# A change to a kernel

A Trainium2 kernel in raw Bass. Each change is traced through the code before it is run; then its result is given, and at the end why.

## The inputs

From the reference program:

~~~python
D_MODEL = 1024
BATCH = 1
SEQ = 512
DEPTH = 1
CONV_CH = D_MODEL
CONV_K = 31
HEAD_DIM = 128
N_HEADS = D_MODEL // HEAD_DIM
DELTA_W = N_HEADS * HEAD_DIM
SHORT_CONV = 5
N_DIR = 2
CHUNK = 64
D_FF = -(-8 * D_MODEL // (3 * 256)) * 256
PLE_DIM = 256
NORM_EPS = 1e-6
LN_EPS = 1e-5
IN_SIZES = (CONV_CH, CONV_CH, DELTA_W, DELTA_W, DELTA_W, DELTA_W,
            N_DIR * N_HEADS, N_DIR * N_HEADS, D_MODEL, D_MODEL)
IN_TOTAL = sum(IN_SIZES)
POOL_WINDOWS = (2, 4, 8, 16)
POOL_WIDTH = D_MODEL // 2
POOL_GROUP = POOL_WIDTH // len(POOL_WINDOWS)
HEAD_DIM_2 = 64
N_HEADS_2 = (D_MODEL // 2) // HEAD_DIM_2
N_KV_HEADS = 2
ATTN_WIDTH = N_HEADS_2 * HEAD_DIM_2
KV_WIDTH = N_KV_HEADS * HEAD_DIM_2
WINDOW = 128
BLOCK = 128
ROPE_THETA = 500000.0
ROT_DIM = HEAD_DIM_2 // 4
MIX_WIDTH = POOL_WIDTH + ATTN_WIDTH
IN_WIDTH = POOL_WIDTH + ATTN_WIDTH + 2 * KV_WIDTH
D_FF_2 = 2816
EPS = 1e-6
NEG_INF = -1e30
_drawn_inputs = setup_inputs
def setup_inputs(seed=0):
    out = dict(first_inputs(seed))
    for name, value in second_inputs(seed + 1).items():
        if name != "x":
            out[name + "_2"] = value
    return out
def setup_inputs(seed=0):
    import zlib
    import numpy as np
    out = dict(_drawn_inputs(seed))
    spreads = {}
    factors = {'conv_dw_b': 5.456,
     'conv_ln_b': 8.0,
     'delta_norm_g': 3.019,
     'g_pl': 5.85,
     'sinks_2': 5.755,
     'ffn2_post_2': 3.535}
    for name, (base, spread) in spreads.items():
        noise = np.random.default_rng([zlib.crc32(name.encode()), seed]).standard_normal(out[name].shape)
        drawn = base * np.exp(spread * noise) if base else spread * noise
        out[name] = __import__('jax').numpy.asarray(drawn.astype(out[name].dtype))
    for name, factor in factors.items():
        out[name] = (out[name] * factor).astype(out[name].dtype)
    return out
~~~

## The kernel

This version passes the check below. Parts that the changes do not touch are left out, as marked.

~~~python
import numpy as np
import concourse.bass as bass
from concourse import mybir
from contextlib import ExitStack
F32 = mybir.dt.float32
F32R = mybir.dt.float32r
ALU = mybir.AluOpType
ACT = mybir.ActivationFunctionType
P = 128
T = 512
D = 1024
KT = D // P
FT = 2816 // P
KH = FT // 2
H = 8
HH = 4
NC = T // P
CK = 31
CP = CK // 2
SK = 5
SP_ = SK // 2
W64 = 64
LEVELS = 6
PT_ = 4
HD2 = 64
NB = T // P
ROT = HD2 // 4
THETA = 500000.0
POOL_W = (2, 4, 8, 16)
NEG = -1e30
EPS = 1e-6
LN_EPS = 1e-5
VEC = ["g_mix", "conv_b", "ln_g", "ln_b", "g_ffn", "g_pl", "g_plp", "g_final",
       "ffn1_pre", "ffn1_post", "mix_pre", "mix_post", "ffn2_pre", "ffn2_post"]
NV = len(VEC) + CK
C_ID, C_ONE, C_TRI, C_LVL, C_I64 = 0, P, 2 * P, 4 * P, 4 * P + 2 * LEVELS * W64
C_END = C_I64 + W64
# ... lines 38 to 45 left out
    for lv in range(LEVELS):
# ... lines 47 to 55 left out
def mixer_table():
    perm = np.zeros((P, P), np.float32)
    for h in range(0, P, HD2):
        for d in range(ROT // 2):
            perm[h + d + ROT // 2, h + d] = -1.0
            perm[h + d, h + d + ROT // 2] = 1.0
    q, k = np.arange(P)[:, None], np.arange(2 * P)[None, :]
    band = np.where((k > q) & (k <= q + P), 0.0, NEG)
    t = np.arange(16)
    edge = np.concatenate([1.0 / np.minimum(t + 1, w) for w in POOL_W])
    return np.concatenate([perm, band, np.broadcast_to(edge, (P, 64))], 1).astype(np.float32)
class Units:
    def __init__(self):
        self.src, self.cols, self.at = [], [], {}
    def add(self, name, src, cols):
        self.at[name] = len(self.src)
        self.src.append(src)
        self.cols.append(cols)
class Outs:
    def __init__(self):
        self.reader, self.at = [], {}
    def add(self, name, reader):
        self.at[name] = len(self.reader)
        self.reader.append(reader)
    def count(self, o):
        return self.reader[:o + 1].count(self.reader[o])
def build(nc, a, out):
    ctx = ExitStack()
    with ctx:
        sems = {}
        def S(name):
            if name not in sems:
                sems[name] = ctx.enter_context(nc.semaphore(name))
            return sems[name]
        ALL = 212832
        base = [nc.sbuf_base + (-nc.sbuf_base) % 32]
        first = base[0]
        def at(name, cols, dtype=F32, offset=None, shape=None):
            if offset is None:
                offset = base[0]
                base[0] += cols * 4 + (-cols * 4) % 32
            assert offset + cols * 4 <= first + ALL, (name, offset + cols * 4 - first - ALL)
            return nc.alloc_sbuf_tensor_at(name, shape or [P, cols], dtype, offset=offset)
        UC = KH * P
# ... lines 100 to 102 left out
        A_OFF = base[0]
        a_hi = at("a_hi", KT * T, F32R, shape=[P, KT, T])
        a_lo = at("a_lo", KT * T, F32R, shape=[P, KT, T])
        X_OFF = base[0]
# ... lines 107 to 117 left out
        R_OFF = base[0]
# ... lines 119 to 121 left out
        id64 = consts[:, C_I64:C_I64 + W64]
        def v(name, t):
            return vec[:, t, VEC.index(name):VEC.index(name) + 1]
        base[0] = R_OFF
        PAD = T + 2 * CP
# ... lines 127 to 133 left out
        gat = at("gat", 6 * 64, shape=[P, 6, NC, 16])
        D_OFF = base[0]
        J = 2 * HH
        en = at("en", J * P, shape=[P, J, P])
        et = at("et", J * P, shape=[P, J, P])
        lc = at("lc", J * W64, shape=[P, J, W64])
        ls = at("ls", 2 * J * W64, shape=[P, 2, J, W64])
        tb = at("tb", J * W64, shape=[P, J, W64])
        ub = at("ub", J * W64, shape=[P, J, W64])
# ... lines 143 to 147 left out
        qd = at("qd", J * P, shape=[P, J, P])
# ... lines 149 to 169 left out
        PW = 16
# ... lines 171 to 174 left out
        Q_OFF = base[0]
# ... lines 176 to 190 left out
        pg = ctx.enter_context(nc.psum_tensor("pg", [P, 2, T], F32))
        pA = ctx.enter_context(nc.psum_tensor("pA", [P, J, P], F32))
        pB = ctx.enter_context(nc.psum_tensor("pB", [P, J, P], F32))
        pC = ctx.enter_context(nc.psum_tensor("pC", [P, J, P], F32))
        c0 = pC[:, 0:HH, :].rearrange("p (j a) b -> p (j a b)", a=1).rearrange("p (j c) -> p j c", c=W64)
        c1 = pC[:, HH:J, :].rearrange("p (j a) b -> p (j a b)", a=1).rearrange("p (j c) -> p j c", c=W64)
        spill_g = nc.dram_tensor("spill_g", [16, P, T], F32, kind="Internal").ap()
        spill_z = nc.dram_tensor("spill_z", [H, P, T], F32, kind="Internal").ap()
        spill_p = nc.dram_tensor("spill_p", [KT, P, T], F32, kind="Internal").ap()
        U = Units()
# ... lines 201 to 206 left out
        def qkv_units(half):
            for h in range(HH * half, HH * half + HH):
                for i in range(3):
                    U.add(("qkv", 3 * h + i), a["w_in"][(2 + i) * KT + h], KT * P)
# ... lines 211 to 219 left out
        def ffn_units(f):
            for m in range(FT):
                U.add(("fg" + f, m), a["w_gu" + f][m], KT * P)
                U.add(("fu" + f, m), a["w_gu" + f][FT + m], KT * P)
            for m in range(KT):
                for i in range(2):
                    U.add(("fd" + f, 2 * m + i), a["w_dn" + f][m, i], KH * P)
        MIX = [("mk", 0), ("mv", 0), ("mq", 0), ("mq", 1), ("mq", 2), ("mu", 3), ("mq", 3),
               ("mu", 2), ("mu", 1), ("mu", 0)]
        MFILL = MIX[5:]
        COL = {"mu": 0, "mq": 4, "mk": 8, "mv": 9}
# ... lines 231 to 234 left out
        for key in MIX:
# ... lines 236 to 239 left out
        N_UNITS = len(U.src)
        O = Outs()
        AUX = {}
        def aux(key, reader):
            O.add(key, reader)
            AUX[key] = len(AUX)
# ... lines 246 to 287 left out
        def ffn_outs(f, nu):
            for m in range(FT):
                O.add(("fg" + f, m), "D")
                if m == 0:
                    aux(("n", nu), "A")
                O.add(("fu" + f, m), "D")
            for m in range(KT):
                O.add(("fd" + f, m), "D" if f == "0" else "A")
# ... lines 296 to 303 left out
        MAUX = {2: [("rp", 3)], 8: [("rp", 4), ("yp", 3)], 11: [("yp", 2)], 14: [("yp", 1)]}
# ... lines 305 to 314 left out
        for i, key in enumerate(MFILL):
            O.add(key, "D")
            for k in MAUX.get(3 * i + 2, []):
                aux(k, "D" if k[0] == "rp" else "A")
        aux(("yp", 0), "A")
        aux(("n", 8), "A")
        aux(("n", 9), "A")
        for i in range(KT):
            O.add(("mo", i), "A")
        aux(("n", 10), "A")
        ffn_outs("2", 11)
        aux(("n", 12), "A")
        NORMS = [KT] * 8 + [PT_] * 2 + [KT] * 3
        SQ = [sum(NORMS[:i]) for i in range(len(NORMS))]
        AD = [sum(NORMS[:i]) - i for i in range(len(NORMS))]
        TAPS = [(2 * pr + i, j) for pr in range(KT // 2) for j in range(CK) for i in range(2)]
        taps_unit = 12
        A_, B_ = 3, 4
        GAP = [20, 10, 4] + [A_, B_] * (LEVELS - 1) + [5, 4, 4, 4, 10]
        TAP = [0, 4, 0] + [0, 5] * (LEVELS - 1) + [0, 2, 5, 5, 4]
        UNIT = 3 * KT
        assert sum(GAP) == 4 * UNIT and taps_unit * (KT - 2) + 4 * sum(TAP) >= len(TAPS)
        def cslot(t):
            return cacc[:, t, :] if t < 2 else cpad[:, t - 2, 0:T]
        def wait(eng, name, value):
            if not isinstance(value, int) or value > 0:
                eng.wait_ge(S(name), value)
        def ev_wait(eng, key):
            o = O.at[key]
            eng.wait_ge(S("ev" + O.reader[o]), O.count(o))
        def unit_out(eng, key, n=None):
            eng.wait_ge(S("gemm"), (U.at[key] if n is None else n) + 1)
        def aux_out(eng, key):
            eng.wait_ge(S("aux"), AUX[key] + 1)
        def bank(key):
            return pg[:, O.at[key] % 2, :]
        def quad(ap, n=HH):
            return ap.rearrange("p (n c) -> p n c", n=n)
        pa2 = pA[:, :, :].rearrange("p (b h k) c -> p b h (k c)", b=2, h=2)
        pb2 = pB[:, :, :].rearrange("p (b h k) c -> p b h k c", b=2, h=2)
        pc2 = pC[:, :, :].rearrange("p (b k) c -> p b (k c)", b=2)
        def chunk(d, r):
            return r if d == 0 else NC - 1 - r
        def filler(R):
            name, i = (("gate", 4 * R) if R < 4 else ("z", 4 * (R - 4)) if R < 6 else ("co", 4 * (R - 6)))
            return [(name, i + f) for f in range(4)]
        def parts(R, g):
            q, end = sum(GAP[:g]), sum(GAP[:g + 1])
            while q < end:
                f = q // UNIT
                e = min(end, (f + 1) * UNIT)
                yield filler(R)[f], q - f * UNIT, e - f * UNIT
                q = e
        def filled(R, g):
            return [key for key, q, e in parts(R, g) if e == UNIT]
        tmps = (tmp1, tmp2)
        SETS = ["h", "conv", "o", "ffn0", "pg", "ffn1", "mix", "out", "ffn2"]
        def set_count(s, t):
            return SETS.index(s) * KT + t + 1
# ... lines 374 to 376 left out
            def load(n, src=None, i=0):
                if not (isinstance(i, int) and n < 4):
                    sp.wait_ge(S("w_lo"), n - 3 + 4 * i)
                sp.dma_start(w_raw[:, n % 4, 0:U.cols[n]], U.src[n] if src is None else src)\
                    .then_inc(S(f"w_in{n % 4}"), 16)
            def side(t, src, ready):
                sp.wait_ge(S(ready[0]), ready[1])
                sp.dma_start(tmps[t % 2][:], src).then_inc(S(f"side{t % 2}"), 16)
            def ev(key):
                return ("ev" + O.reader[O.at[key]], O.count(O.at[key]))
# ... lines 387 to 438 left out
        def _(pe):
            def begin(key):
                o = O.at[key]
                if o >= 2:
                    q = o - 2
                    pe.wait_ge(S("ev" + O.reader[q]), O.count(q))
                return pg[:, o % 2, :]
            def products(n, act, k_n, dst, w_of, part=None, first=True, last=True, ready=None):
                hi, lo = act
                todo = [(k, w, b) for k in range(k_n) for w, b in ((w_hi, hi), (w_hi, lo), (w_lo, hi))]
                for q in range(*(part or (0, len(todo)))):
                    k, w, b = todo[q]
                    if ready and q % 3 == 0:
                        pe.wait_ge(S(ready[0]), ready[1] + k)
                    ins = pe.matmul(dst, w_of(w, n % 2, k), b(k), start=first and q == 0,
                                    stop=last and q == len(todo) - 1)
                return ins
            def fresh(s):
                return ("a_lo", set_count(s, 0))
            def w_tile(w, slot, k):
                return w[:, slot, k * P:(k + 1) * P]
            def act_a(k0=0):
                return (lambda k: a_hi[:, k0 + k, :]), (lambda k: a_lo[:, k0 + k, :])
            def unit(key, act=None, part=None, ready=None):
                n = U.at[key]
                if part is None or part[0] == 0:
                    pe.wait_ge(S("w_lo"), n + 1)
                    begin(key)
                ins = products(n, act or act_a(), KT, bank(key), w_tile, part, ready=ready)
                if part is None or part[1] == UNIT:
                    ins.then_inc(S("gemm"), 1)
            def column_sums(key, src, lhs=ones):
                pe.matmul(begin(key), lhs, src, start=True, stop=True).then_inc(S("aux"), 1)
# ... lines 472 to 501 left out
            for d in range(2):
                pe.matmul(quad(dst[:, 0:64], NC)[:, :, d * 8:d * 8 + 8], tri[d], gat[:, 0, :, d * 8:d * 8 + 8],
                          start=True, stop=True)
            pe.matmul(quad(dst[:, 64:128], NC), ones, gat[:, 0], start=True, stop=True).then_inc(S("aux"), 1)
            def qkv(half):
                for hh in range(HH + 1):
# ... lines 508 to 517 left out
                    if hh:
# ... lines 519 to 528 left out
                        ins.then_inc(S("aux"), 1)
            def gap(R, g):
                for key, q, e in parts(R, g):
                    unit(key, part=(q, e))
            halves = (slice(0, W64), slice(W64, P))
            def small(dst, lhs, rhs):
                for j in range(J):
                    for s in halves:
                        ins = pe.matmul(dst[s, j, :], lhs[s, j, :], rhs[s, j, :] if rhs is not None else id64[s, :],
                                        start=True, stop=True)
                return ins
            def delta(R):
                half, r = divmod(R, NC)
                prob = [(j, j // HH, j % HH, chunk(j // HH, r)) for j in range(J)]
                wait(pe, "g_all", 1)
                wait(pe, "o_acc", R)
                for j, d, hh, c in prob:
                    g_col = gat[:, 0, c, d * 8 + HH * half + hh:d * 8 + HH * half + hh + 1]
                    ins = pe.matmul(pA[:, j, :], g_col.to_broadcast([P, P]), tri[d], start=True, stop=True)
                ins.then_inc(S("grow"), 1)
                for j, d, hh, c in prob:
                    tok = slice(c * P, (c + 1) * P)
                    ins = pe.matmul(pB[:, j, :], kT[:, hh, tok], kT[:, hh, tok], start=True, stop=True)
                ins.then_inc(S("gram"), 1)
                gap(R, 0)
                pe.wait_ge(S("eg"), R + 1)
                for j, d, hh, c in prob:
                    tok = slice(c * P, (c + 1) * P)
                    ins = pe.matmul(pA[:, j, :], kT[:, hh, tok], qT[:, hh, tok], start=True, stop=True)
                ins.then_inc(S("kq"), 1)
                gap(R, 1)
                for lv in range(LEVELS):
                    pe.wait_ge(S("ls"), LEVELS * R + lv + 1)
                    if lv == 0:
                        wait(pe, "s_upd", (NC - 1) * half + r)
                        small(c0, ls[:, 0], None).then_inc(S("y"), 1)
                        gap(R, 2)
                        continue
                    pe.wait_ge(S("t_upd"), LEVELS * R + lv)
                    small(c0, ls[:, lv % 2], ub).then_inc(S("y"), 1)
                    gap(R, 2 * lv + 1)
                    pe.wait_ge(S("ycp"), LEVELS * R + lv)
                    small(c1, tb, yb).then_inc(S("uy"), 1)
                    small(c0, yb, tb).then_inc(S("yt"), 1)
                    gap(R, 2 * lv + 2)
                pe.wait_ge(S("t_upd"), LEVELS * (R + 1))
                lo, hi = halves
                for j in range(J):
                    s, b = (hi, lo) if j < HH else (lo, hi)
                    ins = pe.matmul(c0[b, j, :], en[s, j, b], en[s, j, s], start=True, stop=True)
                ins.then_inc(S("yf"), 1)
                gap(R, 13)
                pe.wait_ge(S("ycp"), LEVELS * (R + 1))
                for j in range(J):
                    b = lo if j < HH else hi
                    ins = pe.matmul(c1[b, j, :], tb[b, j, :], yb[b, j, :], start=True, stop=True)
                ins.then_inc(S("u12"), 1)
                gap(R, 14)
                pe.wait_ge(S("u12s"), R + 1)
                pe.wait_ge(S("kb"), R + 1)
# ... lines 589 to 636 left out
            def norm(nu, key=None):
                pe.wait_ge(S("add"), AD[nu] + KT - 1)
                column_sums(("n", nu), acc[:])
            def ffn(f, nu, s):
                def step(i):
                    for j in range(4):
# ... lines 643 to 651 left out
                        products(U.at[(nm, j // 2)], act_a(), KT, dst, w_tile,
                                 ready=fresh(s) if isinstance(i, int) and j == 0 else None).then_inc(S("gemm"), 1)
                        if isinstance(i, int) and i == 0 and j == 0:
                            norm(nu)
# ... lines 656 to 674 left out
            def rotate(i):
                if i == 0:
                    pe.wait_ge(S("in_c2"), 16)
                ev_wait(pe, ("mq", i - 1) if i else ("mk", 0))
                column_sums(("rp", i), zq[:, i], perm)
            def pooled(g):
                pe.wait_ge(S("wd"), PT_ - g)
                column_sums(("yp", g), wd[:, g], wpool[:, g])
# ... lines 683 to 697 left out
            def scores(s):
                i, n = divmod(s, NB)
                pe.wait_ge(S("qk2"), i + 2)
                wait(pe, "smask", s - 1)
                k0 = 1 if n == 0 else 0
                pe.matmul(pa2[:, s % 2, :, k0 * P:2 * P], qk2[:, i, n * P:(n + 1) * P],
                          kz[:, :, (n - 1 + k0) * P:(n + 1) * P], start=True, stop=True).then_inc(S("scores"), 1)
            def turn(s):
                k0 = 1 if s % NB == 0 else 0
                pe.wait_ge(S("prob"), s + 1)
                wait(pe, "ptcp", s - 1)
                for h in range(2):
                    for kb_ in range(k0, 2):
                        ins = pe.transpose(pb2[:, s % 2, h, kb_, :], sm[:, s % 3, h, kb_ * P:(kb_ + 1) * P], ident)
                ins.then_inc(S("turn"), 1)
# ... lines 713 to 738 left out
            def norm4(nu):
                pe.wait_ge(S("add"), AD[nu] + PT_ - 1)
                column_sums(("n", nu), acc[:])
# ... lines 742 to 749 left out
        def _(act):
            def hi(n, i=0, cols=None):
                act.wait_ge(S(f"w_in{n % 4}"), 16 * (n // 4 + 1) + 16 * i)
                if not (isinstance(i, int) and n < 2):
                    act.wait_ge(S("gemm"), n - 1 + 4 * i)
                c = U.cols[n] if cols is None else cols
                act.activation(w_hi[:, n % 2, 0:c], w_raw[:, n % 4, 0:c], ACT.Copy).then_inc(S("w_hi"), 1)
            def after(key):
                n = U.at[key]
                unit_out(act, key)
                if n + 2 < N_UNITS:
                    hi(n + 2)
            def square(nu, t, src):
                if t == 0:
                    wait(act, "recip", nu)
                    dst = acc[:]
                else:
                    wait(act, "add", AD[nu] + t - 2 if t > 2 else 0)
                    dst = sq[:, t % 2, :]
                act.activation(dst, src, ACT.Square).then_inc(S("sq"), 1)
            def root(nu):
                aux_out(act, ("n", nu))
                act.activation(acc[:], bank(("n", nu)), ACT.Sqrt, scale=1.0 / (P * NORMS[nu]), bias=eps_t[:, 0:1])\
                    .then_inc(S("evA"), 1)
            def high_o(h):
                act.wait_ge(S("on_z"), h + 1)
                act.activation(a_hi[:, h], oT[:, h], ACT.Copy).then_inc(S("a_hi"), 1)
            def root_o(h):
                aux_out(act, ("on", h))
                if h >= 2:
                    act.wait_ge(S("on_g"), h - 1)
                act.activation((acc, rstd)[h % 2][:], bank(("on", h)), ACT.Sqrt, scale=1.0 / P,
                               bias=eps_t[:, 0:1]).then_inc(S("evA"), 1)
# ... lines 783 to 811 left out
            act.wait_ge(S("in_g"), 16)
            act.activation(gat[:, 5, 0, :], gate_p[:, 0:16], ACT.Exp).then_inc(S("gA"), 1)
            act.wait_ge(S("gD"), 1)
            act.activation(gat[:, 2], gat[:, 3], ACT.Exp).then_inc(S("gA"), 1)
            act.wait_ge(S("gA"), 2)
            act.activation(gat[:, 4], gat[:, 2], ACT.Ln, bias=1.0).then_inc(S("gA"), 1)
            ev_wait(act, ("ab",))
            act.activation(gat[:, 1], gat[:, 1], ACT.Sigmoid).then_inc(S("gA"), 1)
            aux_out(act, ("gc",))
            b = bank(("gc",))
            act.activation(gat[:, 2], quad(b[:, 0:64], NC), ACT.Copy).then_inc(S("gA"), 1)
            act.activation(gat[:, 4], quad(b[:, 64:128], NC), ACT.Copy).then_inc(S("evA"), 1)
            act.wait_ge(S("gA"), 5)
            act.activation(gat[:, 3], gat[:, 2], ACT.Exp).then_inc(S("gA"), 1)
            ev_wait(act, ("gc",))
            act.activation(gat[:, 5], gat[:, 4], ACT.Exp).then_inc(S("gA"), 1)
            act.wait_ge(S("gD"), 3)
            act.activation(gat[:, 4], gat[:, 4], ACT.Exp).then_inc(S("g_all"), 1)
            def qkv(half):
                def padded(h, i):
                    key = ("qkv", 3 * h + i)
                    after(key)
                    if h == 0 and i == 0:
                        act.wait_ge(S("a_lo"), KT)
                        act.wait_ge(S("spp"), 16)
                    wait(act, "stap", SK * (3 * (h - 1) + i + 1))
                    act.activation(pad[:, i, SP_:SP_ + T], bank(key), ACT.Copy).then_inc(S("evA"), 1)
                def silu(h, i):
                    act.wait_ge(S("stap"), SK * (3 * h + i + 1))
                    y = sacc[:, h % 2, i]
                    act.activation(y, y, ACT.Silu).then_inc(S("silu"), 1)
                    if i < 2:
                        act.wait_ge(S("silu"), 3 * h + i + 1)
                        if h:
                            aux_out(act, ("l2", h - 1, i))
                        act.activation(sq[:, i, :], y, ACT.Square).then_inc(S("l2sq"), 1)
                for hh in range(HH + 1):
# ... lines 849 to 854 left out
                    if hh:
                        silu(h - 1, 2)
                        for i, s in enumerate((float(P), 1.0)):
                            aux_out(act, ("l2", h - 1, i))
                            wait(act, "qk_fin", 2 * (h - 2) + i + 1)
                            act.activation(l2r[:, i, :], bank(("l2", h - 1, i)), ACT.Sqrt, scale=s,
                                           bias=eps_t[:, 1 + i:2 + i]).then_inc(S("evA"), 1)
                    if hh < HH:
# ... lines 863 to 866 left out
                    if hh:
                        if half and hh == 1:
                            act.wait_ge(S("bv"), 4)
                            act.wait_ge(S("kb"), 4)
# ... lines 871 to 875 left out
            spilled = [0]
            def gap(R, g):
                for key in filled(R, g):
                    after(key)
                    if key[0] == "co":
                        continue
                    k = spilled[0]
                    spilled[0] += 1
                    if k >= 2:
                        act.wait_ge(S(f"spill{k % 2}"), 16 * (k // 2))
                    else:
                        ev_wait(act, ("gla", 6 + k))
                    func, dst = (ACT.Sigmoid, spill_g[key[1]]) if key[0] == "gate" else (ACT.Silu, spill_z[key[1]])
                    act.activation(tmps[k % 2][:], bank(key), func).then_inc(S("evA"), 1)
                    ev_wait(act, key)
                    act.dma_start(dst, tmps[k % 2][:]).then_inc(S(f"spill{k % 2}"), 16)
            lo, hi_ = slice(0, W64), slice(W64, P)
            def delta(R):
                half, r = divmod(R, NC)
                act.wait_ge(S("pre"), 2 * R + 1)
                act.activation(en[:], en[:], ACT.Exp, scale=-1.0).then_inc(S("en"), 1)
                act.wait_ge(S("pre"), 2 * R + 2)
                act.activation(et[:], et[:], ACT.Exp).then_inc(S("et"), 1)
                wait(act, "o", R)
                act.activation(qd[:], pA[:], ACT.Exp).then_inc(S("eg"), 1)
                act.wait_ge(S("L"), R + 1)
                wait(act, "ls", LEVELS * R)
                act.activation(lc[lo], en[lo, :, lo], ACT.Copy)
                act.activation(lc[hi_], en[hi_, :, hi_], ACT.Copy).then_inc(S("lc"), 1)
                for g in range(3):
                    gap(R, g)
                for lv in range(1, LEVELS):
                    act.wait_ge(S("y"), LEVELS * R + lv + 1)
                    act.activation(yb[:], c0, ACT.Copy).then_inc(S("ycp"), 1)
                    gap(R, 2 * lv + 1)
                    gap(R, 2 * lv + 2)
                act.wait_ge(S("yf"), R + 1)
                act.activation(yb[lo, 0:HH], c0[lo, 0:HH], ACT.Copy)
                act.activation(yb[hi_, HH:J], c0[hi_, HH:J], ACT.Copy).then_inc(S("ycp"), 1)
                gap(R, 13)
                gap(R, 14)
                act.wait_ge(S("wt"), R + 1)
                act.activation(kb[:, 0:HH], pA[:, 0:HH], ACT.Copy, scale=-1.0)
                act.activation(kb[:, HH:J], pA[:, HH:J], ACT.Copy, scale=-1.0).then_inc(S("wtcp"), 1)
                gap(R, 15)
                act.wait_ge(S("vn"), R + 1)
                act.activation(bv[:, 0:HH], pB[:, 0:HH], ACT.Copy)
                act.activation(bv[:, HH:J], pB[:, HH:J], ACT.Copy).then_inc(S("vcp"), 1)
                gap(R, 16)
                gap(R, 17)
            qkv(0)
            for R in range(4):
                delta(R)
            qkv(1)
            aux_out(act, ("mean",))
            act.activation(acc[:], bank(("mean",)), ACT.Copy, scale=1.0 / D).then_inc(S("evA"), 1)
            for t in range(KT):
                act.wait_ge(S("xc"), t + 1)
                if t > 2:
                    act.wait_ge(S("cva"), t - 2)
                act.activation(rstd[:] if t == 0 else sq[:, t % 2, :], cslot(t), ACT.Square).then_inc(S("cvs"), 1)
            delta(4)
            aux_out(act, ("var",))
            act.activation(acc[:], bank(("var",)), ACT.Sqrt, scale=1.0 / D, bias=eps_t[:, 3:4]).then_inc(S("evA"), 1)
            delta(5)
            for t in range(KT):
                act.wait_ge(S("xn"), t + 1)
                act.activation(cslot(t), cslot(t), ACT.Silu, scale=v("ln_g", t), bias=v("ln_b", t))\
                    .then_inc(S("ca"), 1)
            for t in range(KT):
# ... lines 946 to 965 left out
            def xset(s, t, g, nu):
                act.activation(a_hi[:, t], x[:, t], ACT.Copy, scale=v(g, t)).then_inc(S("a_hi"), 1)
                square(nu, t, x[:, t])
            for t in range(KT):
# ... lines 970 to 1006 left out
            def rope_tables():
                act.wait_ge(S("rope"), 1)
                act.activation(rsin[:], rcos[:], ACT.Sin).then_inc(S("rsin"), 1)
                act.wait_ge(S("rsin"), 1)
                act.activation(rcos[:], rpos[:].bitcast(F32), ACT.Sin, scale=-1.0, bias=gate_p[:, 58:59])\
                    .then_inc(S("rsin"), 1)
# ... lines 1013 to 1026 left out
            def post(nu, k, s, g, nu2):
                root(nu)
                if s:
                    for t in range(KT):
                        act.wait_ge(S("xu"), KT * k + t + 1)
                        xset(s, t, g, nu2)
# ... lines 1033 to 1041 left out
            def prob(s):
                k0 = P if s % NB == 0 else 0
                act.wait_ge(S("bias"), s + 1)
                for h in range(2):
                    y = sm[:, s % 3, h, k0:]
                    act.activation(y, y, ACT.Exp, scale=HD2 ** -0.5, bias=sml[:, 1, s, h:h + 1],
                                   accum_out=sml[:, 2, s, h:h + 1])
                act.activation(sml[:, 3, s], sml[:, 3, s], ACT.Exp).then_inc(S("exp"), 1)
            def pt_copy(s):
                k0 = 1 if s % NB == 0 else 0
                act.wait_ge(S("turn"), s + 1)
                wait(act, "values", s - 1)
                act.activation(ptb[:, s % 2, :, k0:], pb2[:, s % 2, :, k0:], ACT.Copy).then_inc(S("ptcp"), 1)
            def pooled(g):
                aux_out(act, ("yp", g))
                act.activation(mo[:, g], bank(("yp", g)), ACT.Copy, scale=gate_p[:, 46 + g:47 + g])\
                    .then_inc(S("evA"), 1)
                ev_wait(act, ("yp", g))
                square(8, PT_ - 1 - g, mo[:, g])
# ... lines 1061 to 1091 left out
        def _(dve):
            def lo(n, i=0, cols=None):
                dve.wait_ge(S("w_hi"), n + 1 + 4 * i)
                c = U.cols[n] if cols is None else cols
                dve.tensor_tensor(w_lo[:, n % 2, 0:c], w_raw[:, n % 4, 0:c],
                                  w_hi[:, n % 2, 0:c].bitcast(F32), ALU.subtract).then_inc(S("w_lo"), 1)
            def after(key):
                if U.at[key] + 2 < N_UNITS:
                    lo(U.at[key] + 2)
            def recip(nu):
                ev_wait(dve, ("n", nu))
                dve.reciprocal(rstd[:], acc[:]).then_inc(S("recip"), 1)
                dve.wait_ge(S("recip"), nu + 1)
            def low(s, t, src, scale=None):
                dve.wait_ge(S("a_hi"), set_count(s, t))
                if scale is None:
                    ins = dve.tensor_tensor(a_lo[:, t], src, a_hi[:, t].bitcast(F32), ALU.subtract)
                else:
                    ins = dve.scalar_tensor_tensor(a_lo[:, t], src, scale, a_hi[:, t].bitcast(F32),
                                                   ALU.mult, ALU.subtract)
                ins.then_inc(S("a_lo"), 1)
# ... lines 1113 to 1128 left out
            dve.wait_ge(S("p_hi"), 1)
            dve.tensor_tensor(p_lo[:], praw[:], p_hi[:].bitcast(F32), ALU.subtract).then_inc(S("p_lo"), 1)
            lo(0)
            lo(1)
# ... lines 1133 to 1167 left out
            dt = gate_p[:, 16:32].unsqueeze(1).to_broadcast([P, NC, 16])
            dve.tensor_tensor(gat[:, 2], ab[:, :, 0:16], dt, ALU.add).then_inc(S("gd"), 1)
            dve.tensor_copy(gat[:, 1], ab[:, :, 16:32]).then_inc(S("evD"), 1)
            dve.wait_ge(S("gd"), 1)
            dve.scalar_tensor_tensor(gat[:, 3], gat[:, 2], -1.0, gat[:, 2], ALU.mult, ALU.min).then_inc(S("gd"), 1)
            dve.wait_ge(S("gd"), 2)
            dve.tensor_scalar(gat[:, 0], gat[:, 2], 0.0, None, ALU.max).then_inc(S("gD"), 1)
            dve.wait_ge(S("gD"), 1)
            dve.wait_ge(S("gA"), 3)
            dve.tensor_tensor(gat[:, 0], gat[:, 0], gat[:, 4], ALU.add).then_inc(S("gD"), 1)
            dve.wait_ge(S("gD"), 2)
            ea = gat[:, 5, 0, :].unsqueeze(1).to_broadcast([P, NC, 16])
            dve.scalar_tensor_tensor(gat[:, 0], gat[:, 0], -1.0, ea, ALU.mult, ALU.mult).then_inc(S("g_raw"), 1)
            dve.wait_ge(S("gA"), 7)
            dve.tensor_tensor(gat[:, 4], gat[:, 4], gat[:, 2], ALU.subtract).then_inc(S("gD"), 1)
            dve.tensor_tensor(gat[:, 3], gat[:, 3], gat[:, 1], ALU.mult).then_inc(S("g_k"), 1)
            def qkv(half):
                def short_taps(h, i):
                    n = 3 * h + i
                    ev_wait(dve, ("qkv", n))
                    if h == 0 and i == 0:
                        dve.wait_ge(S("in_s"), 16)
                        dve.wait_ge(S("pzero"), 1)
                    y = sacc[:, h % 2, i]
                    if i < 2:
                        wait(dve, "qk_fin", 2 * (h - 2) + i + 1)
                    else:
                        if h >= 2:
                            dve.wait_ge(S("aux"), AUX[("tr", h - 2, 1)] + 1)
                    for j in range(SK):
                        src, w = pad[:, i, j:j + T], swt[:, i * H + h, j:j + 1]
                        if j == 0:
                            ins = dve.tensor_scalar(y, src, w, None, ALU.mult)
                        else:
                            dve.wait_ge(S("stap"), SK * n + j)
                            ins = dve.scalar_tensor_tensor(y, src, w, y, ALU.mult, ALU.add)
                        ins.then_inc(S("stap"), 1)
                for hh in range(HH + 1):
                    h = HH * half + hh
                    if hh < HH:
                        after(("qkv", 3 * h))
                        if hh == 0 and half:
                            dve.wait_ge(S("o"), 4)
                            dve.memset(pad[:, :, 0:SP_], 0.0)
# ... lines 1212 to 1214 left out
                    if hh:
                        for i, dst in enumerate((qT, kT)):
                            ev_wait(dve, ("l2", h - 1, i))
                            dve.reciprocal(l2r[:, i, :], l2r[:, i, :]).then_inc(S("l2i"), 1)
                            dve.wait_ge(S("l2i"), 2 * (h - 1) + i + 1)
                            if half and hh == 1:
                                dve.wait_ge(S("qdm"), 4)
                            dve.tensor_tensor(dst[:, hh - 1], sacc[:, (h - 1) % 2, i], l2r[:, i, :], ALU.mult)\
                                .then_inc(S("qk_fin"), 1)
                    if hh < HH:
                        after(("qkv", 3 * h + 1))
                        short_taps(h, 1)
                        after(("qkv", 3 * h + 2))
                        short_taps(h, 2)
            def gap(R, g):
                done = (filled(R, g - 1) if g else []) + (filled(R, g) if g == len(GAP) - 1 else [])
                for key in done:
                    after(key)
                    if key[0] == "co":
                        t = key[1]
                        unit_out(dve, key)
                        dve.wait_ge(S(f"side{t % 2}"), 16 * (t // 2 + 1))
                        dve.tensor_tensor(ya[:, t], bank(key), tmps[t % 2][:], ALU.mult).then_inc(S("evD"), 1)
                if R < 4:
                    taps(TAP[g])
            lo_, hi_ = slice(0, W64), slice(W64, P)
            def delta(R):
                half, r = divmod(R, NC)
                def scal(k, j):
                    d, hh = divmod(j, HH)
                    q = d * 8 + HH * half + hh
                    return gat[:, k, chunk(d, r), q:q + 1]
                dve.wait_ge(S("grow"), R + 1)
                if r == 0:
                    dve.wait_ge(S("g_all"), 1)
                    dve.wait_ge(S("aux"), AUX[("tr", HH * half + HH - 1, 1)] + 1)
                    dve.wait_ge(S("evA"), O.count(O.at[("tr", HH * half + HH - 1, 1)]))
                wait(dve, "vn", R)
                for j in range(J):
                    ins = dve.tensor_scalar(en[:, j], pA[:, j], scal(2, j), 0.0, ALU.subtract, ALU.max)
                ins.then_inc(S("pre"), 1)
                wait(dve, "o", R)
                for j in range(J):
                    ins = dve.tensor_scalar(et[:, j], pA[:, j], scal(2, j), 0.0, ALU.subtract, ALU.min)
                ins.then_inc(S("pre"), 1)
                dve.wait_ge(S("gram"), R + 1)
                dve.wait_ge(S("en"), R + 1)
                for j in range(J):
                    ins = dve.scalar_tensor_tensor(en[:, j], pB[:, j], scal(1, j), en[:, j], ALU.mult, ALU.mult)
                ins.then_inc(S("L"), 1)
                gap(R, 0)
                gap(R, 1)
                dve.wait_ge(S("y"), LEVELS * R + 1)
                i64 = id64.unsqueeze(1).to_broadcast([P, J, W64])
                dve.tensor_tensor(ub[:], i64, c0, ALU.subtract).then_inc(S("u_upd"), 1)
                dve.tensor_tensor(tb[:], i64, ls[:, 0], ALU.subtract).then_inc(S("t_upd"), 1)
                dve.wait_ge(S("kq"), R + 1)
                dve.wait_ge(S("etm"), R + 1)
                for d in range(2):
                    s = slice(d * HH, d * HH + HH)
                    ins = dve.tensor_tensor(et[:, s], pA[:, s], et[:, s], ALU.mult)
                ins.then_inc(S("qk"), 1)
                gap(R, 2)
                for lv in range(1, LEVELS):
                    gap(R, 2 * lv + 1)
                    dve.wait_ge(S("uy"), (LEVELS - 1) * R + lv)
                    if lv < LEVELS - 1:
                        dve.tensor_tensor(ub[:], ub[:], c1, ALU.subtract).then_inc(S("u_upd"), 1)
                    else:
                        dve.tensor_tensor(en[lo_, :, lo_], ub[lo_], c1[lo_], ALU.subtract)
                        dve.tensor_tensor(en[hi_, :, hi_], ub[hi_], c1[hi_], ALU.subtract).then_inc(S("u_upd"), 1)
                    dve.wait_ge(S("yt"), (LEVELS - 1) * R + lv)
                    dve.tensor_tensor(tb[:], tb[:], c0, ALU.subtract).then_inc(S("t_upd"), 1)
                    gap(R, 2 * lv + 2)
                dve.wait_ge(S("yf"), R + 1)
                dve.memset(en[hi_, 0:HH, lo_], 0.0)
                dve.memset(en[lo_, HH:J, hi_], 0.0)
                gap(R, 13)
                dve.wait_ge(S("u12"), R + 1)
                dve.tensor_scalar(en[lo_, 0:HH, hi_], c1[lo_, 0:HH], -1.0, None, ALU.mult)
                dve.tensor_scalar(en[hi_, HH:J, lo_], c1[hi_, HH:J], -1.0, None, ALU.mult).then_inc(S("u12s"), 1)
                for g in range(14, 17):
                    gap(R, g)
                dve.wait_ge(S("o"), R + 1)
                for d in range(2):
                    c = chunk(d, r)
                    dst = oT[:, HH * half:HH * half + HH, c * P:(c + 1) * P]
                    src = pA[:, d * HH:d * HH + HH]
                    if r < NC // 2:
                        ins = dve.tensor_copy(dst, src)
# ... lines 1305 to 1326 left out
            for t in range(KT):
                dve.tensor_tensor(cslot(t), cslot(t), acc[:], ALU.subtract).then_inc(S("xc"), 1)
            delta(4)
            ev_wait(dve, ("var",))
# ... lines 1331 to 1414 left out
                def step(k, ins):
                    ins.then_inc(S("ra"), 1)
                    dve.wait_ge(S("ra"), k)
# ... lines 1418 to 1482 left out
            def evac(key, dst):
                unit_out(dve, key)
                dve.tensor_tensor(dst, bank(key), rstd[:], ALU.mult).then_inc(S("evD"), 1)
            def mixed(key):
                after(key)
                if key == ("mk", 0):
                    recip(7)
                name, i = key
                dst = {"mk": zq[:, 0], "mv": zv[:], "mq": zq[:, 1 + i] if name == "mq" else None,
                       "mu": up[:, i, PW:] if name == "mu" else None}[name]
                evac(key, dst)
# ... lines 1494 to 1500 left out
            def bias(s):
# ... lines 1502 to 1514 left out
                dve.wait_ge(S("sneg"), s + 1)
                dve.tensor_tensor(sml[:, 3, s], sml[:, 1, s], nsink[:, i], ALU.subtract).then_inc(S("bias"), 1)
            def normed(s):
                k0 = P if s % NB == 0 else 0
                dve.wait_ge(S("exp"), s + 1)
                dve.tensor_tensor(sml[:, 4, s], sml[:, 2, s], sml[:, 3, s], ALU.add).then_inc(S("den"), 1)
                dve.wait_ge(S("den"), 2 * s + 1)
                dve.reciprocal(sml[:, 4, s], sml[:, 4, s]).then_inc(S("den"), 1)
                dve.wait_ge(S("den"), 2 * s + 2)
                for h in range(2):
                    y = sm[:, s % 3, h, k0:]
                    ins = dve.tensor_scalar(y, y, sml[:, 4, s, h:h + 1], None, ALU.mult)
                ins.then_inc(S("prob"), 1)
            def means(g):
                w, u = win[:, g % 2, PW:], up[:, g, PW:]
                dve.wait_ge(S("win"), PT_ - g)
                dve.scalar_tensor_tensor(wd[:, g], w, 1.0 / POOL_W[g], u, ALU.mult, ALU.subtract)\
                    .then_inc(S("wdm"), 1)
                dve.tensor_tensor(tmp1[:, 0:16], w[:, 0:16], edge[:, g], ALU.mult).then_inc(S("wdm"), 1)
                dve.wait_ge(S("wdm"), 2 * (PT_ - g))
                dve.tensor_tensor(wd[:, g, 0:16], tmp1[:, 0:16], u[:, 0:16], ALU.subtract).then_inc(S("wd"), 1)
                dve.wait_ge(S("wd"), PT_ - g)
            MEANS = {7: 3, 10: 2, 13: 1, 16: 0}
# ... lines 1538 to 1567 left out
        def _(pool):
            def adds(nu):
                for t in range(1, NORMS[nu]):
                    pool.wait_ge(S("sq"), SQ[nu] + t + 1)
                    wait(pool, "add", AD[nu] + t - 1)
                    pool.tensor_tensor(acc[:], acc[:], sq[:, t % 2, :], ALU.add).then_inc(S("add"), 1)
            def delta(R):
                half, r = divmod(R, NC)
                def toks(k, d):
                    q = d * 8 + HH * half
                    return gat[:, k, chunk(d, r), q:q + HH].unsqueeze(2).to_broadcast([P, HH, P])
                def level(lv):
                    pool.wait_ge(S("lc"), R + 1)
                    wait(pool, "y", LEVELS * R + lv - 1)
                    if lv == 2:
                        pool.wait_ge(S("t_upd"), LEVELS * R + 1)
                    q = C_LVL + lv * 2 * W64
                    mask = quad(consts[:, q:q + 2 * W64], 2).unsqueeze(2).to_broadcast([P, 2, HH, W64])
                    pool.tensor_tensor(ls[:, lv % 2].rearrange("p (d h) c -> p d h c", d=2),
                                       lc[:].rearrange("p (d h) c -> p d h c", d=2), mask, ALU.mult)\
                        .then_inc(S("ls"), 1)
                pool.wait_ge(S("et"), R + 1)
                for d in range(2):
                    s = slice(d * HH, d * HH + HH)
                    ins = pool.tensor_tensor(et[:, s], et[:, s], tri[d].unsqueeze(1).to_broadcast([P, HH, P]), ALU.mult)
                ins.then_inc(S("etm"), 1)
                level(0)
                level(1)
                pool.wait_ge(S("eg"), R + 1)
                for d in range(2):
                    s, c = slice(d * HH, d * HH + HH), chunk(d, r)
                    ins = pool.tensor_tensor(qd[:, s], qd[:, s], qT[:, :, c * P:(c + 1) * P], ALU.mult)
                ins.then_inc(S("qdm"), 1)
                pool.wait_ge(S("g_k"), 1)
                wait(pool, "s", (NC - 1) * half + r)
                wait(pool, "vn", R)
                level(2)
                for dst, src, k, name, lv in ((kb, ktok, 3, "kb", 3), (bv, vtok, 1, "bv", 4), (kt, ktok, 4, "kt", 5)):
                    if name != "kb":
                        wait(pool, "o", R)
                    for d in range(2):
                        ins = pool.tensor_tensor(dst[:, d * HH:d * HH + HH], src[:, :, chunk(d, r), :], toks(k, d),
                                                 ALU.mult)
                    ins.then_inc(S(name), 1)
                    level(lv)
            pool.wait_ge(S("in_c"), 16)
            adds(0)
            adds(1)
            for R in range(4):
# ... lines 1617 to 1619 left out
                delta(R)
            pool.wait_ge(S("tap"), len(TAPS))
            for t in range(1, KT):
                wait(pool, "csum", t - 1)
# ... lines 1624 to 1649 left out
def kernel(**inputs):
    import concourse.bacc as bacc
    from concourse.bass_utils import run_bass_kernel_spmd
    def tiles(w):
        k, n = w.shape
        return np.ascontiguousarray(w.reshape(k // P, P, n // P, P).transpose(2, 1, 0, 3).reshape(n // P, P, k))
    def cols(w):
        return np.ascontiguousarray(w.T.reshape(w.shape[1] // P, P, w.shape[0]).transpose(1, 0, 2))
    f = {k: np.asarray(w) for k, w in inputs.items()}
    w_in = f["w_in"][0]
    pre = 2 * D + 4 * D
# ... lines 1661 to 1676 left out
    def down(w):
        return np.ascontiguousarray(w.reshape(2, KH, P, KT, P).transpose(3, 0, 2, 1, 4).reshape(KT, 2, P, KH * P))
    pairs = np.concatenate([np.arange(HD2) + HD2 * h for i in range(4) for h in (i, i + 4)])
    w2, half = f["w_in_2"][0], D // 2
# ... lines 1681 to 1704 left out
    a = {n: nc.dram_tensor("in_" + n, w.shape, mybir.dt.from_np(w.dtype), kind="ExternalInput").ap()
         for n, w in arrays.items()}
    out = nc.dram_tensor("out", (KT, P, T), F32, kind="ExternalOutput").ap()
# ... lines 1708 to 1712 left out
~~~

## The check

Each version is built for the chip and then run in the instruction-level simulator with its race detector on. The run must end, and the outputs must be finite and agree with the reference within bounds. A version can fail by a data race, a semaphore race, a deadlock, NaN or inf, wrong values, a read of memory that it has not written, or a refusal by the build. The simulator fills memory that was never written with NaN and refuses most reads of bytes that still belong to an earlier tile. The race detector takes semaphore waits and drains, with what follows from them, as order. Queue order serves between TensorE's matmuls and transposes, except in the row-tile case below; on another engine it does not order a compute instruction's write after an earlier compute instruction's read, whatever the distance. It also counts as data races, when nothing orders them, two engines on one PSUM bank and 32-partition quadrant, reads included; two matmuls from different row tiles of one tiling mode into one bank and quadrant; and two Pool instructions in which different Q7 cores both read or both write the same 16 partitions, the cores being counted from each operand's start partition. A wait on an engine's compute instruction covers its earlier compute instructions. Most reads of SBUF or PSUM bytes last written under another tensor's name are refused, padding included.

## Change 1, to the kernel above

~~~diff
--- before.py
+++ after.py
@@ -329,8 +329,8 @@
         AD = [sum(NORMS[:i]) - i for i in range(len(NORMS))]
         TAPS = [(2 * pr + i, j) for pr in range(KT // 2) for j in range(CK) for i in range(2)]
         taps_unit = 12
-        A_, B_ = 3, 4
-        GAP = [20, 10, 4] + [A_, B_] * (LEVELS - 1) + [5, 4, 4, 4, 10]
+        A_, B_ = 3, 5
+        GAP = [16, 12, 4] + [A_, B_] * (LEVELS - 1) + [4, 5, 6, 6, 3]
         TAP = [0, 4, 0] + [0, 5] * (LEVELS - 1) + [0, 2, 5, 5, 4]
         UNIT = 3 * KT
         assert sum(GAP) == 4 * UNIT and taps_unit * (KT - 2) + 4 * sum(TAP) >= len(TAPS)
@@ -892,31 +892,33 @@
             lo, hi_ = slice(0, W64), slice(W64, P)
             def delta(R):
                 half, r = divmod(R, NC)
-                act.wait_ge(S("pre"), 2 * R + 1)
-                act.activation(en[:], en[:], ACT.Exp, scale=-1.0).then_inc(S("en"), 1)
-                act.wait_ge(S("pre"), 2 * R + 2)
-                act.activation(et[:], et[:], ACT.Exp).then_inc(S("et"), 1)
+                act.wait_ge(S("pre"), 3 * R + 1)
                 wait(act, "o", R)
                 act.activation(qd[:], pA[:], ACT.Exp).then_inc(S("eg"), 1)
+                act.wait_ge(S("pre"), 3 * R + 2)
+                act.activation(en[:], en[:], ACT.Exp, scale=-1.0).then_inc(S("en"), 1)
+                act.wait_ge(S("pre"), 3 * R + 3)
+                act.activation(et[:], et[:], ACT.Exp).then_inc(S("et"), 1)
                 act.wait_ge(S("L"), R + 1)
                 wait(act, "ls", LEVELS * R)
                 act.activation(lc[lo], en[lo, :, lo], ACT.Copy)
                 act.activation(lc[hi_], en[hi_, :, hi_], ACT.Copy).then_inc(S("lc"), 1)
-                for g in range(3):
-                    gap(R, g)
+                gap(R, 0)
+                gap(R, 1)
                 for lv in range(1, LEVELS):
                     act.wait_ge(S("y"), LEVELS * R + lv + 1)
                     act.activation(yb[:], c0, ACT.Copy).then_inc(S("ycp"), 1)
+                    gap(R, 2 * lv)
                     gap(R, 2 * lv + 1)
-                    gap(R, 2 * lv + 2)
                 act.wait_ge(S("yf"), R + 1)
                 act.activation(yb[lo, 0:HH], c0[lo, 0:HH], ACT.Copy)
                 act.activation(yb[hi_, HH:J], c0[hi_, HH:J], ACT.Copy).then_inc(S("ycp"), 1)
+                gap(R, 12)
                 gap(R, 13)
-                gap(R, 14)
                 act.wait_ge(S("wt"), R + 1)
                 act.activation(kb[:, 0:HH], pA[:, 0:HH], ACT.Copy, scale=-1.0)
                 act.activation(kb[:, HH:J], pA[:, HH:J], ACT.Copy, scale=-1.0).then_inc(S("wtcp"), 1)
+                gap(R, 14)
                 gap(R, 15)
                 act.wait_ge(S("vn"), R + 1)
                 act.activation(bv[:, 0:HH], pB[:, 0:HH], ACT.Copy)
@@ -1227,7 +1229,8 @@
                         after(("qkv", 3 * h + 2))
                         short_taps(h, 2)
             def gap(R, g):
-                done = (filled(R, g - 1) if g else []) + (filled(R, g) if g == len(GAP) - 1 else [])
+                done = [] if g % 2 and g < len(GAP) - 1 else \
+                    [key for q in range(max(g - 2 + g % 2, 0), g + g % 2) for key in filled(R, q)]
                 for key in done:
                     after(key)
                     if key[0] == "co":
@@ -1249,14 +1252,17 @@
                     dve.wait_ge(S("g_all"), 1)
                     dve.wait_ge(S("aux"), AUX[("tr", HH * half + HH - 1, 1)] + 1)
                     dve.wait_ge(S("evA"), O.count(O.at[("tr", HH * half + HH - 1, 1)]))
+                wait(dve, "o", R)
+                for d in range(2):
+                    sl, q = slice(d * HH, d * HH + HH), d * 8 + HH * half
+                    ins = dve.tensor_tensor(et[:, sl], pA[:, sl], gat[:, 2, chunk(d, r), q:q + HH].unsqueeze(2)
+                                            .to_broadcast([P, HH, P]), ALU.subtract)
+                ins.then_inc(S("pre"), 1)
+                dve.wait_ge(S("pre"), 3 * R + 1)
                 wait(dve, "vn", R)
-                for j in range(J):
-                    ins = dve.tensor_scalar(en[:, j], pA[:, j], scal(2, j), 0.0, ALU.subtract, ALU.max)
-                ins.then_inc(S("pre"), 1)
-                wait(dve, "o", R)
-                for j in range(J):
-                    ins = dve.tensor_scalar(et[:, j], pA[:, j], scal(2, j), 0.0, ALU.subtract, ALU.min)
-                ins.then_inc(S("pre"), 1)
+                dve.tensor_scalar(en[:], et[:], 0.0, None, ALU.max).then_inc(S("pre"), 1)
+                dve.wait_ge(S("pre"), 3 * R + 2)
+                dve.tensor_scalar(et[:], et[:], 0.0, None, ALU.min).then_inc(S("pre"), 1)
                 dve.wait_ge(S("gram"), R + 1)
                 dve.wait_ge(S("en"), R + 1)
                 for j in range(J):
@@ -1264,10 +1270,11 @@
                 ins.then_inc(S("L"), 1)
                 gap(R, 0)
                 gap(R, 1)
+                dve.wait_ge(S("ls"), LEVELS * R + 1)
+                i64 = id64.unsqueeze(1).to_broadcast([P, J, W64])
+                dve.tensor_tensor(tb[:], i64, ls[:, 0], ALU.subtract)
                 dve.wait_ge(S("y"), LEVELS * R + 1)
-                i64 = id64.unsqueeze(1).to_broadcast([P, J, W64])
-                dve.tensor_tensor(ub[:], i64, c0, ALU.subtract).then_inc(S("u_upd"), 1)
-                dve.tensor_tensor(tb[:], i64, ls[:, 0], ALU.subtract).then_inc(S("t_upd"), 1)
+                dve.tensor_tensor(ub[:], i64, c0, ALU.subtract).then_inc(S("t_upd"), 1)
                 dve.wait_ge(S("kq"), R + 1)
                 dve.wait_ge(S("etm"), R + 1)
                 for d in range(2):
@@ -1586,13 +1593,13 @@
                     pool.tensor_tensor(ls[:, lv % 2].rearrange("p (d h) c -> p d h c", d=2),
                                        lc[:].rearrange("p (d h) c -> p d h c", d=2), mask, ALU.mult)\
                         .then_inc(S("ls"), 1)
+                level(0)
+                level(1)
                 pool.wait_ge(S("et"), R + 1)
                 for d in range(2):
                     s = slice(d * HH, d * HH + HH)
                     ins = pool.tensor_tensor(et[:, s], et[:, s], tri[d].unsqueeze(1).to_broadcast([P, HH, P]), ALU.mult)
                 ins.then_inc(S("etm"), 1)
-                level(0)
-                level(1)
                 pool.wait_ge(S("eg"), R + 1)
                 for d in range(2):
                     s, c = slice(d * HH, d * HH + HH), chunk(d, r)
~~~

### Trace

1. Hunks in order.
- `A_, B_ = 3, 5` and the new `GAP`: the split of the four filler units per round over 18 gaps (banks of `pg`; sems `gemm`, `w_lo`, `evA`, `evD`).
- ACT `delta`: `qd` exp goes first; `pre` targets become 3R+1, 3R+2, 3R+3; gap calls move.
- DVE `gap`: completed units are handled in pairs of gaps.
- DVE `delta` start: one subtract into `et` from `pA`, then `en` = max, then `et` = min; three `pre` increments per round.
- DVE level 0: `tb` is written after `ls`, `ub` after `y`; one `t_upd` on `ub`; the first `u_upd` increment goes.
- Pool: `level(0)` and `level(1)` come before the `et` mask.

2. GAP arithmetic. 16+12+4 = 32, five times 8 = 40, 4+5+6+6+3 = 24; total 96 = 4·24, so the assertion holds. The length is 3+10+5 = 18, and `TAP` is unchanged. Running ends are 16, 28, 32, 35, 40, 43, 48, 51, 56, 59, 64, 67, 72, 76, 81, 87, 93, 96. Units end at 24 (g1), 48 (g6), 72 (g12) and 96 (g17). In `parts`, g1 yields (16,24) of unit 0, then (0,4) of unit 1, and `filled` sees `e == UNIT`. At g6 and g12 the end coincides with a unit end, and the loop stops there without an empty part.

3. Does the DVE `gap` handle each unit exactly once? For even g the range is `range(g-2, g)`: g=0 gives none, g=2 gives 0,1, g=8 gives 6,7, g=14 gives 12,13, g=16 gives 14,15. Odd g below 17 gives nothing. At g=17, `max(17-2+1, 0)` = 16 and the end is 18, so 16,17. All eighteen gaps are covered without repetition. Unit 0 is served at gap 2, unit 1 at gap 8, unit 2 at gap 14, unit 3 at gap 17.

4. ACT gap coverage: 0,1; then `gap(R, 2 * lv)` and `gap(R, 2 * lv + 1)` for lv 1..5 give 2..11; then 12,13; 14,15; 16,17. Each occurs once and in order, so the `spilled` numbering keeps its sequence.

5. Can a PE unit start wait on something behind it? `unit` waits `w_lo` ≥ n+1 and the evacuation two outputs back.
- Unit 1 starts in g1; its low half comes from the previous round's last gaps.
- Unit 2 starts in g7 (lv 3). It needs DVE `after(unit 0)` at gap 2, before the DVE level loop, which needs ACT `hi` at gap 1, which needs unit 0's `gemm` in PE g1. All of that is earlier.
- Unit 3 starts in g13. It needs DVE gap 8 (lv 3), which needs ACT gap 6. ACT now does that after copying level 3's `c0`; PE issues that `y` after g6, which finished unit 1. PE passes lv 3 to 5 without needing unit 3.
- The next round's unit 0 needs DVE gap 14, after `u12`; ACT handles g12 after `yf`, issued after g12. PE issues `u12` after g13, and g13 does not need gap 14.
No cycle appears. For `co`, DVE's `unit_out` for unit 1 comes at gap 8 and PE has finished it at g6. The aux order around the deltas and the SP issue order are in lines left out; the order of filler events on each engine is unchanged.

6. `pre` counting. Per round DVE increments on the second subtract, on `en` and on the `et` min: after round R, 3(R+1). ACT waits 3R+1, 3R+2, 3R+3. At R=0: 1, 2, 3; at R=4: 13, 14, 15; at R=7: 22, 23, 24. DVE alone increments, in order. Besides DVE's own waits for 3R+1 and 3R+2, no other printed line waits on `pre`.

7. PSUM `pA`: do ACT and DVE read it together? DVE reads `pA` only in the two subtracts, and the second carries `pre`. ACT's `act.activation(qd[:], pA[:], ACT.Exp)` waits 3R+1, covering both. DVE's next read waits `kq`, whose PE writer waited `eg`. So ACT's read, DVE's read and PE's rewrite are in a chain. Meanwhile PE fills `pB`, other banks.

8. SBUF `et` as scratch. Write: `dve.tensor_tensor(et[:, sl], pA[:, sl], ...)` after `wait(dve, "o", R)`, which the old `et` write also had. The `en` instruction waits `pre` 3R+1 before reading it; the in-place min waits 3R+2, so `en`'s read is done; ACT's exp waits 3R+3. The Skill's VectorE page warns that a same-engine read-after-write is not safe without a semaphore, and these two waits supply it. `en` keeps `wait(dve, "vn", R)`.

9. Operands of the subtract. For d=0, `sl` is 0:4; for d=1, 4:8. `gat[:, 2, chunk(d, r), q:q + HH]` is [P,4], unsqueezed and broadcast to [P,4,128], matching `pA[:, sl]`. With d=1, half=1, q = 12, columns 12..15, the same columns `scal(2, j)` named. One PSUM input and one SBUF input, fp32 output in SBUF: legal for VectorE. `g_all` is awaited at r = 0, and `gat[:,2]` was written before it. max and min of the same difference give the old values.

10. `qd` earlier: `wait(act, "o", R)` still precedes the write, guarding the last round's reader. Pool's multiply still waits `eg`.

11. Level 0 on DVE. `tb` reads `ls[:, 0]` after `ls` ≥ 6R+1: the previous rounds left 6R and the first increment is `level(0)`, so that means this round's level 0. Old `tb` readers on PE end with the `u12` matmul of R-1, and DVE waited `u12` ≥ R in that round. `ub` waits `y` ≥ 6R+1, past PE's lv 5 reading of the old `ub`. Then `t_upd` on `ub` covers the earlier `tb`, so PE's `t_upd` ≥ 6R+1 covers both. Does `level(2)` overwrite `ls[:, 0]` too early? It waits the same `t_upd` 6R+1 and `y` 6R+1, so both DVE's and PE's reads are done. DVE's later `tb - c0` waits `yt`, which descends from that `t_upd`.

12. `u_upd` now counts 5 per round instead of 6. No printed wait names it; PE, ACT and Pool use `t_upd`. The rest of PE's `delta` is left out; its consumers of `en` go through `t_upd` and `u12s` in the printed part.

13. Pool reorder. `level(0)` waits `lc` ≥ R+1. ACT writes `lc` after its `et` exp and after `L`; `L` needs `en` and `gram`. None of these needs `etm`. DVE's `etm` wait comes after `t_upd` 6R+1, which needs only `ls` 6R+1 and `y`. Pool issues `etm` before `level(2)`, which is the first to wait `t_upd`. At R=1, `level(0)` waits `y` ≥ 5 and `level(1)` ≥ 6: the last readers of slots 0 and 1. All Pool operands start at partition 0, so cores keep their partitions.

14. Weighing. No fault follows from the printed lines; counters, coverage and orderings all resolve. The riskiest new access is the use of `et` as both difference and clamp result, closed by `dve.wait_ge(S("pre"), 3 * R + 2)`; next comes ACT's `qd` read of `pA`, closed by `act.wait_ge(S("pre"), 3 * R + 1)`. The remaining doubt is an unseen wait on `u_upd` or `pre`. The forecast is that the version passes.

Verdict before the run: it passes the check (chance of passing: 89 in 100).

### Result

The version passed the check.

## Why change 1 passed

A near version failed with a data race:

~~~text
PsumBankConflict: PSUM bank conflict (core 0): DVE READ(pA) and the earlier Activation READ(pA) both use PSUM bank 2, partitions 0-31, and nothing orders them: the earlier instruction is Activation instruction #136 and engine DVE is only synchronized with Activation instructions through #135.
Prior Instruction I-10090 : ACT Activation wait:S[grow]>=1 out=[dt.float32@qd_83_set:[[1024, 128], [1, 1024]]] in=[dt.float32@pA_set:[[1024, 128], [1, 1024]], 0, 1, 0] func=ActivationFunctionType.Exp  update:S[eg]++1
[cut]
~~~

From that version to this one:

~~~diff
--- before.py
+++ after.py
@@ -553,5 +553,4 @@
                 gap(R, 0)
                 pe.wait_ge(S("eg"), R + 1)
-                pe.wait_ge(S("pre"), 2 * R + 2)
                 for j, d, hh, c in prob:
                     tok = slice(c * P, (c + 1) * P)
@@ -894,10 +893,10 @@
             def delta(R):
                 half, r = divmod(R, NC)
-                act.wait_ge(S("grow"), R + 1)
+                act.wait_ge(S("pre"), 3 * R + 1)
                 wait(act, "o", R)
                 act.activation(qd[:], pA[:], ACT.Exp).then_inc(S("eg"), 1)
-                act.wait_ge(S("pre"), 2 * R + 1)
+                act.wait_ge(S("pre"), 3 * R + 2)
                 act.activation(en[:], en[:], ACT.Exp, scale=-1.0).then_inc(S("en"), 1)
-                act.wait_ge(S("pre"), 2 * R + 2)
+                act.wait_ge(S("pre"), 3 * R + 3)
                 act.activation(et[:], et[:], ACT.Exp).then_inc(S("et"), 1)
                 act.wait_ge(S("L"), R + 1)
@@ -1254,12 +1253,15 @@
                     dve.wait_ge(S("aux"), AUX[("tr", HH * half + HH - 1, 1)] + 1)
                     dve.wait_ge(S("evA"), O.count(O.at[("tr", HH * half + HH - 1, 1)]))
+                wait(dve, "o", R)
+                for d in range(2):
+                    sl, q = slice(d * HH, d * HH + HH), d * 8 + HH * half
+                    ins = dve.tensor_tensor(et[:, sl], pA[:, sl], gat[:, 2, chunk(d, r), q:q + HH].unsqueeze(2)
+                                            .to_broadcast([P, HH, P]), ALU.subtract)
+                ins.then_inc(S("pre"), 1)
+                dve.wait_ge(S("pre"), 3 * R + 1)
                 wait(dve, "vn", R)
-                for j in range(J):
-                    ins = dve.tensor_scalar(en[:, j], pA[:, j], scal(2, j), 0.0, ALU.subtract, ALU.max)
-                ins.then_inc(S("pre"), 1)
-                wait(dve, "o", R)
-                for j in range(J):
-                    ins = dve.tensor_scalar(et[:, j], pA[:, j], scal(2, j), 0.0, ALU.subtract, ALU.min)
-                ins.then_inc(S("pre"), 1)
+                dve.tensor_scalar(en[:], et[:], 0.0, None, ALU.max).then_inc(S("pre"), 1)
+                dve.wait_ge(S("pre"), 3 * R + 2)
+                dve.tensor_scalar(et[:], et[:], 0.0, None, ALU.min).then_inc(S("pre"), 1)
                 dve.wait_ge(S("gram"), R + 1)
                 dve.wait_ge(S("en"), R + 1)
~~~

The easiest place to break was PSUM `pA`, which both DVE and ACT read at the start of each round. ACT's `act.activation(qd[:], pA[:], ACT.Exp)` now follows `act.wait_ge(S("pre"), 3 * R + 1)`. DVE places that increment on the second of its two subtracts, the last of its opening reads of `pA`; the wait covers the first subtract too.

After that, `eg` orders PE's rewrite behind ACT's read, and DVE waits `kq` before it reads `pA` again.

The near version shows what the line prevents. There the same activation waited, of its own round's events, only `act.wait_ge(S("grow"), R + 1)`, and DVE's `tensor_scalar` reads of `pA` also started from `grow`. The message names DVE READ(pA) and Activation READ(pA), I-10090 waiting `S[grow]>=1`, in bank 2, partitions 0-31. It does not print the DVE instruction; likely it is one of those `tensor_scalar` reads.

The rule comes from the check, which counts reads, and from the message; the Trainium skill's PSUM page agrees, with ScalarE-read against VectorE-read measured as a real collision. The near version was not run on a chip. The kernel before the change was protected by ACT waiting `pre` 2R+2 before `qd`.

Moving both clamps to SBUF `et` lets ACT start once the subtracts are done.

The trace in hindsight. Step 7 decided it: ACT's `pre` 3R+1 follows both subtracts, and `kq` follows `eg`. Recounted and sound: gap ends 16 to 96, DVE service at gaps 2, 8, 14 and 17, three `pre` increments per round, and `y` waits of 5 and 6 at R=1.

Step 5 is false at R=0 and at R=4: "its low half comes from the previous round's last gaps". Round 0 has no previous round, so that low half must come from earlier code; the unit order there is left out. Before round 4, ACT's printed order puts `qkv(1)` after `delta(3)`, so there it must come from the `qkv` units. The finding does not depend on it.

Step 7's "DVE reads `pA` only in the two subtracts" holds only for the opening of a round: DVE reads `pA` again after `kq` and after `o`. Step 12 is wrong to list ACT among the users of `t_upd`: no printed ACT line waits on it. Steps 5 and 12 rest in part on left-out lines. The pass settles, for the simulator, the open doubt over an unseen wait on `u_upd` or `pre`, and the absence of a deadlock.

To carry over. When an ACT read of a PSUM tensor is moved earlier, check that every DVE read of the same bank and 32-partition quadrant is ordered before or after it, not just the PE write; two reads collide too.
